# A change to a kernel

A Trainium2 kernel in raw Bass. Each change is traced through the code before it is run; then its result is given, and at the end why.

## The inputs

From the reference program:

~~~python
D_MODEL = 1024
BATCH = 1
SEQ = 256
DEPTH = 2
N_MIXERS = 2
N_A = (DEPTH + 1) // 2
N_B = DEPTH // 2
D_FF = 2816
LRU_WIDTH = D_MODEL
LRU_HEADS = 16
LRU_HEAD_DIM = LRU_WIDTH // LRU_HEADS
LRU_C = 8.0
CONV_WIDTH = 4
SG_WIDTH = D_MODEL
SG_HEADS = 8
SG_HEAD_DIM = SG_WIDTH // SG_HEADS
CHUNK = 128
NORM_EPS = 1e-6
N_META = 16
ATT_HEAD_DIM = 64
ATT_HEADS = D_MODEL // ATT_HEAD_DIM
ATT_KV_HEADS = ATT_HEADS // 8
ATT_WIDTH = ATT_HEADS * ATT_HEAD_DIM
ATT_KV_WIDTH = ATT_KV_HEADS * ATT_HEAD_DIM
WINDOW = 128
ATT_BLOCK = 128
ROT_DIM = ATT_HEAD_DIM // 4
ROPE_THETA = 500000.0
M_HEADS = 4
M_V_DIM = D_MODEL // M_HEADS
M_QK_DIM = M_V_DIM // 2
M_WIDTH = M_HEADS * M_V_DIM
M_QK_WIDTH = M_HEADS * M_QK_DIM
CHUNK_2 = 64
CONV_K = 4
MIX_WIDTH = ATT_WIDTH + M_WIDTH
SPLIT_SIZES = (ATT_WIDTH, ATT_KV_WIDTH, ATT_KV_WIDTH, ATT_WIDTH,
               M_QK_WIDTH, M_QK_WIDTH, M_WIDTH, M_HEADS, M_HEADS, M_WIDTH, M_WIDTH)
IN_WIDTH = sum(SPLIT_SIZES)
EPS = 1e-6
def setup_inputs(seed=0):
    out = dict(first_inputs(seed))
    for name, value in second_inputs(seed + 1).items():
        if name != "x":
            out[name + "_2"] = value
    return out
def setup_inputs(seed=0):
    import zlib
    import numpy as np
    out = dict(_drawn_inputs(seed))
    spreads = {}
    factors = {'rec_gate_a_b': 8.0,
     'rec_gate_x_b': 8.0,
     'sg_v_norm': 3.509,
     'norm_g_2': 8.0,
     'attn_q_norm_g_2': 8.0,
     'attn_k_norm_g_2': 8.0,
     'attn_sink_2': 8.0,
     'mlstm_conv_b_2': 46.096,
     'mlstm_b_i_2': 64.0,
     'mlstm_out_norm_g_2': 8.0}
    for name, (base, spread) in spreads.items():
        noise = np.random.default_rng([zlib.crc32(name.encode()), seed]).standard_normal(out[name].shape)
        drawn = base * np.exp(spread * noise) if base else spread * noise
        out[name] = __import__('jax').numpy.asarray(drawn.astype(out[name].dtype))
    for name, factor in factors.items():
        out[name] = (out[name] * factor).astype(out[name].dtype)
    return out
~~~

## The kernel

This version passes the check below. Parts that the changes do not touch are left out, as marked.

~~~python
import numpy as np
import concourse.bass as bass
from concourse import mybir
from contextlib import ExitStack
P = 128
D = 1024
NC8 = D // P
SEQ = 256
META = 16
L = META + SEQ
FF = 2816
NF = FF // P
DEPTH = 2
KU = 4
CU = 256
# ... lines 16 to 20 left out
ATT_H, DH, M_H, QK_D = 16, 64, 4, 128
# ... lines 22 to 24 left out
AW = 3 * P
LT = [(0, 128), (128, 256), (256, 272)]
NT = len(LT)
TAIL = 16
# ... lines 29 to 34 left out
_at = 0
for _n, _w in CONST_W.items():
    CONST_AT[_n] = _at
    _at += _w
CONST_ALL = _at
def constants():
# ... lines 41 to 48 left out
    c["tmask"][:] = NEG * hidden(2 * P + i[:, None] % TAIL, np.arange(L)[None])
    c["mmask"][:] = BIG * (i[None] < i[:, None])
    half = ROT // 2
    for h0 in (0, DH):
# ... lines 53 to 55 left out
    c["swap"][i, (i + DH) % P] = 1
    c["head_mean"][i, i // DH] = 1.0 / DH
# ... lines 58 to 60 left out
    for h0 in (0, DH):
# ... lines 62 to 64 left out
    for k in range(NC8 + 1):
        for e in range(2):
            c["sel"][2 * k + e, k * P + e * DH:k * P + (e + 1) * DH] = 1
    return np.concatenate([c[n] for n in CONST_W], 1)
PAR = {}
for _t, _rows in enumerate([
# ... lines 71 to 79 left out
def plan():
    units, pairs, phases = [], [], {}
    def phase(name, src, layer, rows, cols):
        ub, pb = len(units), len(pairs)
        for c0 in cols:
            ks = []
            k = 0
            while k < rows:
                n = min(KU, rows - k) if rows - k != 6 else 3
                ks.append((k, n))
                k += n
            pairs.append([(len(units) + j, k0, n) for j, (k0, n) in enumerate(ks)])
            units.extend((src, layer, k0, n, c0) for k0, n in ks)
        phases[name] = (ub, pb, len(cols))
# ... lines 94 to 112 left out
UNITS, PAIRS, PHASES = plan()
STREAM = ("kv", "mif", "aq", "mqk", "mv", "mo", "ag", "mg")
STREAM_UNITS = sum(2 * PHASES[n + "0"][2] for n in STREAM)
ITEMS = [(g, hd) for g in range(2) for hd in [None, *range(8 * g, 8 * g + 8)]]
VISITS = {u: [] for u in range(STREAM_UNITS)}
VISITS[4].append(("msq", 0))
for _c in range(8):
    VISITS[6 + 2 * (_c // 2)].append(("msq", _c + 1))
VISITS[13].append(("rs", 0))
# ... lines 122 to 135 stand in the diff
                attn_q_norm_g_2, attn_k_norm_g_2, attn_sink_2, mlstm_conv_w_2, mlstm_conv_b_2, mlstm_b_i_2,
                mlstm_b_f_2, mlstm_out_norm_g_2, w_out_2, out):
    fp32, fp32r = mybir.dt.float32, mybir.dt.float32r
    ALU, ACT = mybir.AluOpType, mybir.ActivationFunctionType
    MUL, ADD, SUB, MAX, MIN = ALU.mult, ALU.add, ALU.subtract, ALU.max, ALU.min
# ... lines 141 to 144 left out
    with ExitStack() as ctx:
        def sb(name, shape, dt=fp32):
            return ctx.enter_context(nc.sbuf_tensor(name, shape, dt))
        def sem(name):
            return ctx.enter_context(nc.semaphore(name))
# ... lines 150 to 159 left out
        ones = sb("ones", [P, P])
# ... lines 161 to 169 left out
        bank = [ctx.enter_context(nc.psum_tensor(f"bank{i}", [P, 512], fp32)) for i in range(8)]
# ... lines 171 to 198 left out
        mvt = region(3, D)
        prob = region(2, AW)
        score = region(2, MW)
        pt = region(2, AW)
        va_t = region(3, P)
# ... lines 204 to 207 left out
        qc = pt[:, :, 0:L]
# ... lines 209 to 213 left out
        den_s = region(8, 4)
# ... lines 215 to 217 left out
        n_sq = pt[:, :, 0:L]
        gate_x, gate_t = prob[:, :, 0:L], region(2)
# ... lines 220 to 226 left out
        w_loaded = [sem(f"w_loaded{i}") for i in range(RING)]
        hi_made = sem("hi_made")
        lo_made = sem("lo_made")
        unit_done = sem("unit_done")
        first_done = sem("first_done")
        tile_read = sem("tile_read")
        act_hi = sem("act_hi")
        act_ready = sem("act_ready")
        act_new = sem("act_new")
        silu_done = sem("silu_done")
        gate_scaled = sem("gate_scaled")
        par_loaded, con_loaded, x_loaded, blk_loaded, sg_loaded = (
            sem(n) for n in ("par_loaded", "con_loaded", "x_loaded", "blk_loaded", "sg_loaded"))
        ones_set, zero_set = sem("ones_set"), sem("zero_set")
        par_t, par_ready = sem("par_t"), sem("par_ready")
        xt_done, xt_read = sem("xt_done"), sem("xt_read")
        sq_done, sum_done, rms_done, rstd_ready = (sem(n) for n in ("sq_done", "sum_done", "rms_done", "rstd_ready"))
        pool_ch = sem("pool_ch")
        dch = sem("dch")
        ach = sem("ach")
        final_new, fin_sq = sem("final_new"), sem("fin_sq")
        conv_new, gates_mm, gates_sig, ax_new, mult2, mult_new, rec_gelu, rec_bx = (
            sem(n) for n in ("conv_new", "gates_mm", "gates_sig", "ax_new", "mult2", "mult_new", "rec_gelu", "rec_bx"))
        decay_e = sem("decay_e")
        decay_v = sem("decay_v")
        sg_gelu, sg_sum, sg_rms, ws_tr, vt_tr, vt_read, sg_mm, sg_read, ws_read, sg_rs, sg_sqs = (
            sem(n) for n in ("sg_gelu", "sg_sum", "sg_rms", "ws_tr", "vt_tr", "vt_read", "sg_mm", "sg_read", "ws_read",
                             "sg_rs", "sg_sqs"))
        qsq_new, msq_mm, rs_new, rt_mm, rt_read, rot_mm, qc_new, q_ready = (
            sem(n) for n in ("qsq_new", "msq_mm", "rs_new", "rt_mm", "rt_read", "rot_mm", "qc_new", "q_ready"))
        cos_ready, kx_mm, kx_read, k_swapped = sem("cos_ready"), sem("kx_mm"), sem("kx_read"), sem("k_swapped")
        tail_new = sem("tail_new")
        s_mm, s_max, s_exp, s_rec, s_prob, s_tr, s_pt, s_pv, s_out = (
            sem(n) for n in ("s_mm", "s_max", "s_exp", "s_rec", "s_prob", "s_tr", "s_pt", "s_pv", "s_out"))
# ... lines 261 to 266 stand in the diff
        gate_act = sem("gate_act")
        ot_tr, ot_read, stored = sem("ot_tr"), sem("ot_read"), sem("stored")
        block = ctx.enter_context(nc.Block())
        NORMS = ["in01", "rec_b", "in02", "in11", "sg_b", "in12", "final", "kv0", "kv1"]
        def xview(t, k, n):
# ... lines 272 to 282 left out
        def _(sp):
# ... lines 284 to 298 left out
            for n, src in (("attn_q_norm_g_2", attn_q_norm_g_2), ("attn_k_norm_g_2", attn_k_norm_g_2)):
                t, r, k = PAR[n]
                for e in range(2):
                    sp.dma_start(par_rows[r:r + k, t, e * DH:(e + 1) * DH], src).then_inc(par_loaded, 16)
            def load(U, src, wait):
                n = UNITS[U][3]
                if wait is not None:
# ... lines 306 to 322 left out
            def gate_up(name):
                ub, pb, _ = PHASES[name]
                src, l, _, _, _ = UNITS[ub]
                cols = dram[src][l].rearrange("(s k p) (f j n) -> s f j p k n", k=KU, p=P, f=2, n=CU)
                first = 1 if ub == 0 else 0
                def turn(i):
                    for j in range(4):
                        U = ub + j
                        wait = U - RING + 1 + 4 * i
                        load(U, cols[j % 2, j // 2, i], None if isinstance(i, int) and wait <= 0 else wait)
# ... lines 333 to 338 left out
            for dst, src in ((blocks_a, rec_gate_a_w), (blocks_x, rec_gate_x_w)):
                for e in range(2):
                    sp.dma_start(dst[e * DH:(e + 1) * DH, :, e * DH:(e + 1) * DH],
# ... lines 342 to 345 left out
            for l in range(DEPTH):
                heads = attn_sink_2[l].rearrange("(g c e) -> g e c", g=2, e=2)
                for g in range(2):
                    for e in range(2):
                        src = heads[g, e].rearrange("(c o) -> c o", o=1).broadcast_to((4, TAIL))
                        dst = sink_tail[e * DH:(e + 1) * DH, 2 * l + g:2 * l + g + 1]
                        for c in range(4):
                            sp.dma_start(dst[c * TAIL:(c + 1) * TAIL, :], src[c:c + 1, :].rearrange("c t -> t c")).then_inc(sg_loaded, 16)
            sp.dma_start(sinks[:, :], attn_sink_2.rearrange("(o l) h -> o (l h)", o=1).broadcast_to((P, DEPTH * ATT_H))).then_inc(sg_loaded, 16)
            for g, src in enumerate((mlstm_b_i_2, mlstm_b_f_2)):
# ... lines 356 to 382 left out
        def _(pe):
            mm = nc.tensor.matmul
            def unit(U, k0, n, pair, npair_off, xs, N, first, last, ready, off, tiles=2, wide_x=False):
# ... lines 386 to 388 left out
                for m in range(tiles):
# ... lines 390 to 393 left out
                    for j in range(n):
                        k = k0 + j
                        if m == 0 and ready is not None:
# ... lines 397 to 402 left out
                        mm(acc, wh, xh, start=first and j == 0, stop=False)
                        mm(acc, wh, xl, start=False, stop=False)
                        i_ = mm(acc, wl, xh, start=False, stop=last and j == n - 1)
# ... lines 406 to 411 left out
            def pair(pr, xs, N, ready=None, after=None, tiles=2, wide_x=False):
                us = units_of(pr)
                for j, (U, k0, n) in enumerate(us):
                    unit(U, k0, n, pr, 0, xs, N, j == 0, j == len(us) - 1, ready, 0, tiles, wide_x)
                    if after is not None:
                        after(j)
            xs, ys = (x_hi, x_lo), (y_hi, y_lo)
            def norm_sum(n, T0):
                pe.wait_ge(sq_done, n + 1)
                mm(bank[4][:, T0:L], ones[:, :], sumsq[:, T0:L], start=True, stop=True).then_inc(sum_done, 1)
            def in_phase(name, n, ready):
# ... lines 423 to 426 left out
                with pe.Fori(1, FF // CU) as i:
                    off_half[0] = 4 * i
                    for p in range(2):
                        us = units_of(pb + p)
                        for j, (U, k0, nk) in enumerate(us):
# ... lines 432 to 463 left out
            for c in range(NC8):
# ... lines 465 to 467 left out
                mm(bank[4 + c % 4][:, 0:SEQ], blocks_a[:, c, :], rec_x[:, c, :], start=True, stop=True)
                mm(bank[4 + c % 4][:, SEQ:2 * SEQ], blocks_x[:, c, :], rec_x[:, c, :], start=True,
# ... lines 470 to 490 left out
            for t in range(2):
                i_ = mm(bank[4][:, t:t + 1], sumsq[:, META + t * P:META + (t + 1) * P], ones[:, 0:1], start=True, stop=True)
# ... lines 493 to 503 left out
            for c in range(NC8):
# ... lines 505 to 508 left out
                for t in range(2):
                    i_ = mm(bank[4 + c % 4][:, t * P:(t + 1) * P], v_tok[:, t, c * P:(c + 1) * P], ws_t[:, c, :],
# ... lines 511 to 519 left out
            for l in range(DEPTH):
                I0 = len(ITEMS) * l
                def msq(c):
                    n = 9 * l + c
                    if c == 0:
                        pe.wait_ge(rms_done, 8 + l)
                        if l:
                            pe.wait_ge(m_hm, M_H * l)
                    pe.wait_ge(qsq_new, n + 1)
                    for t, (a, b) in enumerate(LT):
                        at = NR * t + 2 * c
                        i_ = mm(bank[4][0:b - a, at:at + 2], qsq[:, n % 2, a:b], cst("head_mean"), start=True, stop=True)
                    i_.then_inc(msq_mm, 1)
                def rt():
                    pe.wait_ge(rs_new, l + 1)
                    for t, (a, b) in enumerate(LT):
                        i_ = tr(bank[5][0:NR, a:b], norms[0:b - a, 3, NR * t:NR * (t + 1)], ident[0:b - a, 0:b - a])
                    i_.then_inc(rt_mm, 1)
                def rot(c):
# ... lines 539 to 549 left out
                    mm(x1[:, 0:L], rot_g[:, 0 if c else 1, :], src, start=True, stop=True)
                    at = CONST_AT["sel"] + c * P
                    mm(x2[:, 0:L], con[0:NR, at:at + P], r_t[0:NR, :], start=True, stop=True).then_inc(rot_mm, 1)
                def kx():
                    pe.wait_ge(q_ready, 9 * l + 2)
                    mm(bank[4][:, 0:L], cst("swap"), k_att, start=True, stop=True)
                    for t, (a, b) in enumerate(LT):
                        tr(bank[5][0:b - a, t * P:(t + 1) * P], v_att[:, a:b], ident)
                    pe.wait_ge(g_exp, l + 1)
                    for t, (a, b) in enumerate(LT):
                        for w, r in enumerate((3, 5)):
                            at = 3 * P + 8 * t + 4 * w
# ... lines 562 to 589 stand in the diff
                        if v == 0:
                            pe.wait_ge(q_ready, 9 * (l + 1))
                        else:
                            pe.wait_ge(s_max, n)
                        if hd is None:
                            pe.wait_ge(tail_new, 2 * l + g + 1)
                            rows = slice(g * DH, (g + 1) * DH)
                            i_ = mm(bank[4][:, 0:L], q_tail[rows, g, :], k_att[rows, :], start=True, stop=True)
                        else:
                            e = hd % 2
                            rows = slice(e * DH, (e + 1) * DH)
                            kk = k_att if g == e else k_swap
                            qh = q[rows, hd // 2, :]
# ... lines 603 to 614 stand in the diff
                                i_ = tr(bank[5][0:TAIL, 2 * P:3 * P], p[:, 2 * P:2 * P + TAIL], ident)
                            else:
                                i_ = tr(bank[5][:, j * P:(j + 1) * P], p[:, j * P:(j + 1) * P], ident)
                        i_.then_inc(s_tr, 1)
                def mvt_chunk(c):
# ... lines 620 to 623 left out
                    for t, (a, b) in enumerate(LT):
                        i_ = tr(bank[6][0:b - a, t * P:(t + 1) * P], mv[:, c, a:b], ident)
                    i_.then_inc(mt_tr, 1)
                def ml(hd, stage):
                    n = M_H * l + hd
                    if stage == 0:
                        if hd == 0:
                            pe.wait_ge(qk_new, NC8 * (l + 1))
# ... lines 632 to 639 stand in the diff
                            i_ = mm(bank[5][0:b - a, MOFF[t]:MOFF[t] + L - a], qk[:, 4 + hd, a:b], qk[:, hd, a:L],
                                    start=True, stop=True)
                        i_.then_inc(m_qk, 1)
                    if stage == 1:
                        pe.wait_ge(m_pt_new, n + 1)
                        if hd == 0:
                            pe.wait_ge(mt_read, NC8 * (l + 1))
                            pe.wait_ge(s_out, 10 * (l + 1))
                        else:
                            pe.wait_ge(m_hm, n)
                        for w in range(2):
                            for t, (a, b) in enumerate(LT):
                                at = (2 * hd + w) * P
                                mm(bank[6 + w][:, a:L], mvt[0:b - a, t, at:at + P], m_pt[0:b - a, MOFF[t]:MOFF[t] + L - a],
                                   start=t == 0, stop=t == 2)
                        for j, (ja, jb) in enumerate(LT):
                            for t, (a, b) in enumerate(LT[:j + 1]):
                                at = MOFF[t] + ja - a
                                i_ = mm(bank[4][0:jb - ja, 400 + j:401 + j], m_pt[0:b - a, at:at + jb - ja],
                                        ones[0:b - a, 0:1], start=t == 0, stop=t == j)
# ... lines 660 to 672 stand in the diff
                do = dict(msq=msq, rs=lambda n: None, rt=lambda n: rt(), rot=rot, kx=lambda n: kx(), att=att,
                          silu=lambda n: None, mvt=mvt_chunk, ml=lambda hs: ml(*hs))
                u = [0]
                def visits(j):
                    if l == 0 and u[0] == 1:
                        for c in range(NC8):
                            pe.wait_ge(fin_sq, c + 1)
                            i_ = mm(bank[4][:, 0:L], ones[:, :], mv[:, c, :], start=c == 0, stop=c == NC8 - 1)
# ... lines 681 to 683 left out
                    for kind, n in VISITS[u[0]]:
                        do[kind](n)
# ... lines 686 to 705 left out
        def _(act):
# ... lines 707 to 716 left out
            def split_x(dst, k, N, src, scale=None):
                if scale is None:
                    i_ = nc.scalar.copy(xview(dst, k, N), src)
                else:
                    i_ = activation(xview(dst, k, N), src, ACT.Copy, scale=scale)
# ... lines 722 to 728 left out
            def gate_turn(pb, ub, i, first=None):
# ... lines 730 to 732 left out
                if first is not None:
# ... lines 734 to 739 left out
                for m in range(2):
                    act.wait_ge(tile_read, 2 * pb + 2 + m + 1 + o4)
                    if isinstance(i, int):
                        dst = xview(y_hi, 2 * i + m, SEQ)
                    else:
                        dst = y_hi[:, bass.ds(i * (2 * SEQ) + m * SEQ, SEQ)]
                        act.wait_ge(tile_read, 1)
                    nc.scalar.copy(dst, ffn_h[:, m, :]).then_inc(act_hi, 1)
# ... lines 748 to 752 left out
            def out_phase(name, g, N=SEQ, T0=META, before=None):
                ub, pb, npairs = PHASES[name]
                for p in range(npairs):
                    for U, _, _ in units_of(pb + p):
                        split_w(U + LEAD)
                        if before is not None:
                            before()
                            before = None
                    for m in range(2):
                        c = 2 * p + m
                        act.wait_ge(tile_read, 2 * (pb + p) + m + 1)
                        if g is not None:
# ... lines 765 to 848 left out
            for l in range(DEPTH):
                I0 = len(ITEMS) * l
# ... lines 851 to 857 left out
                def att(v):
                    if v < len(ITEMS):
                        g, hd = ITEMS[v]
                        n = I0 + v
# ... lines 862 to 865 left out
                        s, pr = score[:, i, :], prob[:, i, :]
                        nm, den, es = att_s[:, 3 * i + 1, :], att_s[:, 3 * i + 2, :], att_s[:, 6 + i, :]
                        sink = sink_tail[:, 2 * l + g:2 * l + g + 1] if hd is None else sinks[:, l * ATT_H + hd:l * ATT_H + hd + 1]
                        activation(es[:, 0:2], nm[:, 0:2], ACT.Exp, bias=sink)
                        if hd is None:
                            i_ = activation(pr[:, 0:L], s[:, 0:L], ACT.Exp, bias=nm[:, 0:1], accum_out=den[:, 0:1])
                        else:
# ... lines 873 to 893 stand in the diff
                    act.wait_ge(mt_tr, NC8 * l + c + 1)
                    nc.scalar.copy(mvt[:, 0:2, c * P:(c + 1) * P], bank[6][:, 0:2 * P].rearrange("p (t n) -> p t n", n=P))
                    nc.scalar.copy(mvt[0:TAIL, 2, c * P:(c + 1) * P], bank[6][0:TAIL, 2 * P:3 * P]).then_inc(mt_read, 1)
                def ml(hd, stage):
                    n = M_H * l + hd
                    if stage == 0:
                        act.wait_ge(m_bc, n + 1)
                        if n:
                            act.wait_ge(m_pt_new, n)
                        def e(t, x0, x1, src):
                            a, b = LT[t]
                            return activation(m_arg[0:b - a, MOFF[t] + x0 - a:MOFF[t] + x1 - a], src, ACT.Exp, scale=-1.0,
                                              bias=g_tok[0:b - a, t, hd:hd + 1])
                        act.wait_ge(m_arg_new, n + 1)
                        e(0, P, L, bank[4][:, P:L])
                        e(1, 2 * P, L, bank[4][:, 2 * P:L])
                        for t, (a, b) in enumerate(LT):
                            i_ = e(t, a, b, m_arg[0:b - a, MOFF[t]:MOFF[t] + b - a])
                        i_.then_inc(m_exp_new, 1)
                    if stage == 1:
                        act.wait_ge(m_num, n + 1)
                        for w in range(2):
                            i_ = activation(n_sq[:, w, :], bank[6 + w][:, 0:L], ACT.Square)
                        i_.then_inc(m_sq, 1)
                    if stage == 3:
                        act.wait_ge(m_bb, n + 1)
                        if n:
                            act.wait_ge(m_hm, n)
                        nc.scalar.copy(s_b, bank[5][:, 0:L]).then_inc(m_sb, 1)
# ... lines 923 to 929 stand in the diff
                        k = c if ph == "ag" else NC8 + c
                        act.wait_ge(act_new, 16 + 16 * l + k + 1)
                        src = q if ph == "ag" else mv
                        i_ = nc.scalar.copy(y_hi[:, k * L + T0:(k + 1) * L], src[:, c, T0:L])
                        i_.then_inc(act_hi, 1)
                u = 0
                later = None
                for ph in STREAM:
                    pb = PHASES[f"{ph}{l}"][1]
                    for p in range(PHASES[f"{ph}{l}"][2]):
                        for j, (U, _, _) in enumerate(units_of(pb + p)):
                            split_w(U + LEAD)
                            if later:
                                gate_chunks(*later)
                                later = None
                            if u == 1 and l == 0 or u == 0 and l == 1:
                                root(7 + l, 0)
                            if j == 1:
# ... lines 948 to 966 left out
                                if ph in ("ag", "mg"):
# ... lines 968 to 971 left out
                                    later = (ph, p)
                            for kind, n in VISITS[u]:
                                do[kind](n)
                            u += 1
                out_phase(f"proj{l}", (lambda c: pcol("norm_g_2", NC8 + c)) if l == 0 else None, N=L, T0=0,
                          before=lambda: gate_chunks(*later))
        @block.gpsimd
        def _(pool):
            nc.gpsimd.memset(ones[:, :], 1.0)
# ... lines 981 to 985 left out
            TT = nc.gpsimd.tensor_tensor
            chain = [0]
            def link(i_):
                chain[0] += 1
                i_.then_inc(pool_ch, 1)
                pool.wait_ge(pool_ch, chain[0])
# ... lines 992 to 1038 left out
            for l in range(DEPTH):
                I0 = len(ITEMS) * l
                def att(v):
                    if 1 <= v <= len(ITEMS):
                        g, hd = ITEMS[v - 1]
                        n = I0 + v - 1
                        i = (v - 1) % 2
                        pr, rec = prob[:, i, :], att_s[:, 8 + i, :]
                        TS = nc.gpsimd.tensor_scalar
                        pool.wait_ge(s_rec, n + 1)
                        if hd is None:
# ... lines 1050 to 1053 left out
                def msq(c):
# ... lines 1055 to 1060 left out
                    if c == 0 and l:
                        pool.wait_ge(m_hm, M_H * l)
# ... lines 1063 to 1071 left out
                for u in range(STREAM_UNITS):
                    for kind, n in VISITS[u]:
                        if kind in ("att", "msq", "rot"):
                            dict(att=att, msq=msq, rot=rot)[kind](n)
# ... lines 1076 to 1078 left out
        def _(dve):
            V = nc.vector
            TT, TS, STT = V.tensor_tensor, V.tensor_scalar, V.scalar_tensor_tensor
            chain = [0]
            def link(i_):
                chain[0] += 1
                i_.then_inc(dch, 1)
                dve.wait_ge(dch, chain[0])
# ... lines 1087 to 1095 left out
            def split_x(dst_lo, dst_hi, k, N, src, count, scale=None):
                dve.wait_ge(act_hi, count + 1)
                hi = xview(dst_hi, k, N).bitcast(fp32)
                if scale is None:
                    i_ = TT(xview(dst_lo, k, N), src, hi, SUB)
                else:
                    i_ = STT(out=xview(dst_lo, k, N), in0=src, scalar=scale, in1=hi, op0=MUL, op1=SUB)
# ... lines 1103 to 1120 left out
            def scaled(pr, m, dst, N, T0, off=0):
                wait_tile(pr, m, off)
                TT(dst, tile(pr, m, N), rstd[:, T0:L], MUL).then_inc(tile_read, 1)
            def gate_turn(pb, ub, i, f, count, first=None):
# ... lines 1125 to 1128 left out
                if first is not None:
# ... lines 1130 to 1150 left out
            def out_phase(name, g, count, half=0.5, N=SEQ, T0=META, before=None):
                ub, pb, npairs = PHASES[name]
                for p in range(npairs):
                    for U, _, _ in units_of(pb + p):
                        split_w(U + LEAD)
                        if before is not None:
                            before()
                            before = None
                    for m in range(2):
                        c = 2 * p + m
                        wait_tile(pb + p, m)
                        STT(out=h[:, c, T0:L], in0=tile(pb + p, m, N), scalar=half, in1=h[:, c, T0:L], op0=MUL,
# ... lines 1163 to 1177 left out
            link(STT(out=decay[:, 0, :], in0=lam, scalar=-1.0, in1=lam, op0=MUL, op1=MIN))
            def log1p(dst, e, t0, t1, t2):
# ... lines 1180 to 1184 left out
                for k in (15, 13, 11, 9, 7, 5, 3):
                    link(STT(out=t2, in0=t2, scalar=1.0 / k, in1=t1, op0=ADD, op1=MUL))
                link(STT(out=t2, in0=t2, scalar=1.0, in1=t0, op0=ADD, op1=MUL))
                link(TS(dst, t2, 2.0, None, MUL))
# ... lines 1189 to 1202 left out
            for p in range(4):
# ... lines 1204 to 1209 left out
                for k in range(4):
                    for m in range(2):
# ... lines 1212 to 1215 left out
                        else:
                            i_ = STT(out=rec_x[:, c, :], in0=src, scalar=w, in1=rec_x[:, c, :], op0=MUL, op1=ADD)
# ... lines 1218 to 1228 left out
            def mult_square(c):
# ... lines 1230 to 1233 left out
                STT(out=rec_p[:, c, 0:SEQ], in0=t, scalar=2.0, in1=ffn_h[:, c % 2, :], op0=MUL, op1=MUL).then_inc(mult2, 1)
# ... lines 1235 to 1283 left out
            for c in range(NC8):
                dve.wait_ge(sg_mm, c + 1)
                for t in range(2):
                    i_ = STT(out=sg_s[:, c, t * P:(t + 1) * P], in0=bank[4 + c % 4][:, t * P:(t + 1) * P],
# ... lines 1288 to 1303 left out
            for c in range(NC8):
                STT(out=h[:, c, META:L], in0=h[:, c, META:L], scalar=pcol("final_norm", c), in1=rstd[:, META:L], op0=MUL,
# ... lines 1306 to 1309 left out
            def rsqrt(y, x, t):
# ... lines 1311 to 1313 left out
                for _ in range(3):
                    link(TT(t, y, y, MUL))
                    link(STT(out=t, in0=t, scalar=-0.5, in1=x, op0=MUL, op1=MUL))
                    link(STT(out=y, in0=t, scalar=1.5, in1=y, op0=ADD, op1=MUL))
            link(V.memset(norms[:, :, :], 1.0))
            link(V.memset(den_s[:, :, :], 1.0))
            link(V.memset(g_tok[:, :, :], 0.0))
            for l in range(DEPTH):
                I0 = len(ITEMS) * l
                narrow = l == DEPTH - 1
                T0 = META if narrow else 0
                def tables():
                    gq, gk = pcol("attn_q_norm_g_2", l), pcol("attn_k_norm_g_2", l)
                    sc = DH ** -0.5
# ... lines 1328 to 1333 left out
                def gates_in(pr):
                    wait_tile(pr, 1)
                    b0 = bank[(2 * pr) % 4]
                    if l:
                        dve.wait_ge(m_hm, M_H * l)
# ... lines 1339 to 1343 left out
                    STT(out=g_row[0:4, 1, :], in0=g_row[0:4, 0, :], scalar=-1.0, in1=g_row[0:4, 0, :], op0=MUL,
                        op1=MIN).then_inc(g_nx, 1)
                def forget_rows():
                    dve.wait_ge(g_e, l + 1)
                    log1p(g_row[0:4, 5, :], g_row[0:4, 2, :], g_row[0:4, 1, :], exp_b[0:4, :], m_b[0:4, :])
                    link(STT(out=g_row[0:4, 1, :], in0=g_row[0:4, 0, :], scalar=0.0, in1=g_row[0:4, 5, :], op0=MIN, op1=SUB))
# ... lines 1350 to 1354 left out
                def rs():
# ... lines 1356 to 1358 left out
                    link(TS(norms[0:TAIL, 0, W:W + NR], bank[4][0:TAIL, W:W + NR], EPS, None, ADD))
                    rsqrt(norms[:, 3, :], norms[:, 0, :], norms[:, 1, :])
                    V.tensor_copy(norms[:, 2, :], norms[:, 3, :]).then_inc(rs_new, 1)
                def rot(c):
                    n = 9 * l + c
                    x1, x2 = (bank[6], bank[7]) if c % 2 == 0 else (bank[4], bank[5])
                    dst = k_att if c == 0 else q[:, c - 1, :]
# ... lines 1366 to 1370 left out
                    TT(dst, t, x2[:, 0:L], MUL).then_inc(q_ready, 1)
                def kx():
                    dve.wait_ge(kx_mm, l + 1)
                    V.tensor_copy(va_t[:, 0:2, :], bank[5][:, 0:2 * P].rearrange("p (t n) -> p t n", n=P))
                    V.tensor_copy(va_t[0:TAIL, 2, :], bank[5][0:TAIL, 2 * P:3 * P])
                    V.tensor_copy(g_tok[:, 0:2, :], bank[5][:, 3 * P:3 * P + 16].rearrange("p (t n) -> p t n", n=8))
                    V.tensor_copy(g_tok[0:TAIL, 2, :], bank[5][0:TAIL, 3 * P + 16:3 * P + 24]).then_inc(kx_read, 1)
                def att(v):
                    if v == 0:
                        dve.wait_ge(q_ready, 9 * (l + 1))
                        for g in range(2):
                            for e in range(2):
                                i_ = V.tensor_copy(
                                    q_tail[g * DH:(g + 1) * DH, g, e * DH:(e + 1) * DH].rearrange("p (c t) -> p c t", t=TAIL),
                                    q[e * DH:(e + 1) * DH, 4 * g:4 * g + 4, 2 * P:L])
                            i_.then_inc(tail_new, 1)
                    if v < len(ITEMS):
                        g, hd = ITEMS[v]
                        n = I0 + v
                        i = v % 2
                        s, mx, nm = score[:, i, :], att_s[:, 3 * i, :], att_s[:, 3 * i + 1, :]
                        sink = sink_tail[:, 2 * l + g:2 * l + g + 1] if hd is None else sinks[:, l * ATT_H + hd:l * ATT_H + hd + 1]
# ... lines 1393 to 1395 left out
                        if hd is None:
                            link(V.tensor_tensor_reduce(s[:, 0:L], bank[4][:, 0:L], cst("tmask"), 1.0, sink, ADD, MAX, mx[:, 0:1]))
                        else:
                            am = cst("amask")
                            V.tensor_tensor_reduce(s[:, 0:P], bank[4][:, 0:P], am[:, 0:P], 1.0, sink, ADD, MAX, mx[:, 0:1])
# ... lines 1401 to 1409 stand in the diff
                                          bank[7][:, 0:DH].rearrange("p (c t) -> p c t", t=TAIL)).then_inc(s_out, 1)
                        elif hd % 2:
                            dve.wait_ge(s_pv, n + 1)
                            V.tensor_copy(q[:, hd // 2, 0:2 * P], bank[7][:, 0:2 * P]).then_inc(s_out, 1)
                def att_later(v):
                    if v < len(ITEMS):
                        i = v % 2
                        dve.wait_ge(s_exp, I0 + v + 1)
                        link(TT(att_s[:, 10 + i, 0:2], att_s[:, 3 * i + 2, 0:2], att_s[:, 6 + i, 0:2], ADD))
                        V.reciprocal(att_s[:, 8 + i, 0:2], att_s[:, 10 + i, 0:2]).then_inc(s_rec, 1)
                def conv(p):
                    for k in range(1, 4):
                        for m in range(2):
# ... lines 1423 to 1426 left out
                            i_ = STT(out=qk[:, c, :], in0=pre[:, m, k:k + L], scalar=w, in1=qk[:, c, :], op0=MUL, op1=ADD)
# ... lines 1428 to 1431 left out
                def ml(hd, stage):
                    n = M_H * l + hd
                    if stage == 0:
                        dve.wait_ge(m_bc, n + 1)
                        if n:
                            dve.wait_ge(m_pt_new, n)
                        for t, (a, b) in enumerate(LT):
                            i_ = TT(m_arg[0:b - a, MOFF[t]:MOFF[t] + b - a], bank[4][0:b - a, a:b],
                                    con[0:b - a, CONST_AT["mmask"]:CONST_AT["mmask"] + b - a], ADD)
                        i_.then_inc(m_arg_new, 1)
                def ml_later(hd, stage):
                    n = M_H * l + hd
                    small = ((slice(0, P), slice(0, 2)), (slice(0, TAIL), slice(2, 3)))
                    if stage == 0:
# ... lines 1446 to 1450 left out
                        STT(out=m_pt[:, 0:W01], in0=bank[5][:, 0:W01], scalar=QK_D ** -0.5, in1=m_arg[:, 0:W01], op0=MUL,
                            op1=MUL)
                        STT(out=m_pt[0:TAIL, W01:MW], in0=bank[5][0:TAIL, W01:MW], scalar=QK_D ** -0.5,
                            in1=m_arg[0:TAIL, W01:MW], op0=MUL, op1=MUL).then_inc(m_pt_new, 1)
                    if stage == 1:
                        dve.wait_ge(m_num, n + 1)
                        for r, c in small:
                            i_ = TS(den_s[r, 0, c], bank[4][r, 400 + c.start:400 + c.stop], -1.0, None, MUL)
# ... lines 1459 to 1473 stand in the diff
                        link(TT(den_s[:, 5, 0:3], den_s[:, 3, 0:3], den_s[:, 1, 0:3], MUL))
                        if n:
                            dve.wait_ge(m_bb, n)
                        for j, (a, b) in enumerate(LT):
                            i_ = TS(diag[0:b - a, j, 0:b - a], ident[0:b - a, 0:b - a], den_s[0:b - a, 5, j:j + 1], 0.25,
                                    MUL, MUL)
                        i_.then_inc(m_diag, 1)
                    if stage == 3:
                        dve.wait_ge(m_sb, n + 1)
                        for w in range(2):
                            c = 2 * hd + w
                            t = gate_x2[:, w, :]
                            i_ = STT(out=t, in0=bank[6 + w][:, 0:L], scalar=pcol("mlstm_out_norm_g_2", l * NC8 + c),
                                     in1=s_b, op0=MUL, op1=MUL)
                        link(i_)
                        for w in range(2):
                            c = 2 * hd + w
                            dve.wait_ge(gate_act, G0 + c + 1)
                            i_ = STT(out=mv[:, c, T0:L], in0=mv[:, c, T0:L], scalar=1.0, in1=gate_x2[:, w, T0:L], op0=ADD,
# ... lines 1493 to 1496 left out
                def gated(ph, p):
                    g = 1 if ph == "ag" else 2
                    for m in range(2):
                        dve.wait_ge(gate_act, G0 + 8 * g + 2 * p + m + 1)
                        i_ = STT(out=gate_x[:, m, T0:L], in0=gate_t[:, m, T0:L], scalar=1.0, in1=gate_x[:, m, T0:L], op0=ADD,
                                 op1=MUL)
                    link(i_)
                    for m in range(2):
                        c = 2 * p + m
                        if ph == "ag":
                            if m == 0:
                                dve.wait_ge(s_out, 10 * (l + 1))
                            i_ = STT(out=q[:, c, T0:L], in0=gate_x[:, m, T0:L], scalar=0.5, in1=q[:, c, T0:L], op0=MUL,
                                     op1=MUL)
                        else:
                            if m == 0:
                                dve.wait_ge(m_hm, M_H * l + p + 1)
                            i_ = TT(mv[:, c, T0:L], mv[:, c, T0:L], gate_x[:, m, T0:L], MUL)
                        i_.then_inc(act_new, 1)
                def gated_lo(ph, p):
                    for m in range(2):
# ... lines 1518 to 1520 left out
                        cols = slice(k * L + T0, (k + 1) * L)
                        src = q if ph == "ag" else mv
                        TT(y_lo[:, cols], src[:, c, T0:L], y_hi[:, cols].bitcast(fp32), SUB).then_inc(act_ready, 1)
                def nothing(n):
                    return None
                do = dict(msq=nothing, rs=lambda n: rs(), rt=nothing, rot=rot, kx=lambda n: kx(), att=att,
                          silu=nothing, mvt=nothing, ml=lambda hs: ml(*hs))
                do_later = dict(att=att_later, ml=lambda hs: ml_later(*hs))
                u = 0
                later, gate_later = [], None
                for ph in STREAM:
                    pb = PHASES[f"{ph}{l}"][1]
                    for p in range(PHASES[f"{ph}{l}"][2]):
                        pr = pb + p
                        for j, (U, _, _) in enumerate(units_of(pr)):
# ... lines 1536 to 1538 left out
                            for kind, n in later:
                                do_later[kind](n)
# ... lines 1541 to 1543 left out
                            later = []
# ... lines 1545 to 1574 left out
                                        scaled(pr, m, gate_x[:, m, T0:L], L - T0, T0)
                                    gate_later = (ph, p)
                            for kind, n in VISITS[u]:
                                for k_, n_ in later:
                                    do_later[k_](n_)
                                later = [(kind, n)] if kind in do_later else []
                                do[kind](n)
                            u += 1
                def rest():
                    gated(*gate_later)
                    gated_lo(*gate_later)
                out_phase(f"proj{l}", (lambda c: pcol("norm_g_2", NC8 + c)) if l == 0 else None,
                          SPLITS.get("x_kv1"), half=1.0, N=L - T0, T0=T0, before=rest)
            for g in range(4):
                t, c0 = g // 2, 4 * (g % 2)
                dve.wait_ge(ot_tr, g + 1)
                V.tensor_copy(orow[:, t, c0 * P:(c0 + 4) * P], bank[4 + g][:, :]).then_inc(ot_read, 1)
# ... lines 1592 to 1597 left out
def kernel(**inputs):
# ... lines 1599 to 1606 left out
    args = [nc.dram_tensor(n, a.shape, _mybir.dt.from_np(a.dtype), kind="ExternalInput").ap() for n, a in arrays.items()]
    for i, (shape, dtype) in enumerate(_OUTS):
        args.append(nc.dram_tensor(f"out_{i}_dram", shape, _mybir.dt.from_np(_np.dtype(dtype)), kind="ExternalOutput").ap())
# ... lines 1610 to 1612 left out
~~~

## The check

Each version is built for the chip and then run in the instruction-level simulator with its race detector on. The run must end, and the outputs must be finite and agree with the reference within bounds. A version can fail by a data race, a semaphore race, a deadlock, NaN or inf, wrong values, a read of memory that it has not written, or a refusal by the build. The simulator fills memory that was never written with NaN and refuses most reads of bytes that still belong to an earlier tile.

## Change 1, to the kernel above

~~~diff
--- before.py
+++ after.py
@@ -122,14 +122,16 @@
 VISITS[14].append(("rt", 0))
 for _u, _cs in ((15, [0]), (16, [1, 2]), (17, ["kx", 3]), (18, [4, 5]), (19, [6, 7, 8])):
     VISITS[_u] += [("kx", 0) if c == "kx" else ("rot", c) for c in _cs]
-for _v in range(len(ITEMS) + 2):
-    VISITS[20 + _v * 16 // (len(ITEMS) + 2)].append(("att", _v))
-VISITS[21].append(("silu", 0))
+for _p in range(4):
+    VISITS[14 + 2 * _p].insert(0, ("silu", _p))
+ATT_STEPS = len(ITEMS) + 3
+for _v in range(ATT_STEPS):
+    VISITS[20 + _v * 16 // ATT_STEPS].append(("att", _v))
 for _c in range(8):
     VISITS[22 + 2 * (_c // 2)].append(("mvt", _c))
 for _h in range(M_H):
-    for _s in range(4):
-        VISITS[35 + 4 * _h + _s].append(("ml", (_h, _s)))
+    for _s, _at in enumerate((0, 2, 3, 5)):
+        VISITS[min(35 + 4 * _h + _at, STREAM_UNITS - 1)].append(("ml", (_h, _s)))
 def build_stack(nc: bass.Bass, consts, x, ffn1_norm, ffn1_w_in, ffn1_w_out, mix_norm, ffn2_norm, ffn2_w_in, ffn2_w_out,
                 rec_w_in, rec_conv_w, rec_conv_b, rec_gate_a_w, rec_gate_a_b, rec_gate_x_w, rec_gate_x_b, rec_lambda,
                 rec_w_out, sg_w_in, sg_v_norm, sg_w_s, sg_b_s, sg_w_out, final_norm, meta_2, norm_g_2, w_in_2,
@@ -261,6 +263,7 @@
         g_nx, g_e, g_cm, g_exp = (sem(n) for n in ("g_nx", "g_e", "g_cm", "g_exp"))
         tap0, conv2_new, qk_new = sem("tap0"), sem("conv2_new"), sem("qk_new")
         mt_tr, mt_read = sem("mt_tr"), sem("mt_read")
+        ms_read = sem("ms_read")
         m_bc, m_qk, m_arg_new, m_exp_new, m_pt_new, m_num, m_sq, m_den, m_ms, m_diag, m_bb, m_sb, m_hm = (
             sem(n) for n in ("m_bc", "m_qk", "m_arg_new", "m_exp_new", "m_pt_new", "m_num", "m_sq", "m_den", "m_ms",
                              "m_diag", "m_bb", "m_sb", "m_hm"))
@@ -562,28 +565,6 @@
                             i_ = tr(bank[5][0:b - a, at:at + 4], g_row[0:4, r, a:b], ident[0:4, 0:4])
                     i_.then_inc(kx_mm, 1)
                 def att(v):
-                    if v >= 2:
-                        g, hd = ITEMS[v - 2]
-                        n = I0 + v - 2
-                        vc = slice(g * DH, (g + 1) * DH)
-                        p = pt[:, v % 2, :]
-                        pe.wait_ge(s_pt, n + 1)
-                        if hd is None:
-                            if n > 0:
-                                pe.wait_ge(s_out, (n // 9) * 5)
-                            for e in range(2):
-                                o, cols = bank[7][e * DH:(e + 1) * DH, 0:DH], slice(e * DH, (e + 1) * DH)
-                                mm(o, va_t[:, 0, vc], p[:, 0:P][:, cols], start=True, stop=False)
-                                mm(o, va_t[:, 1, vc], p[:, P:2 * P][:, cols], start=False, stop=False)
-                                i_ = mm(o, va_t[0:TAIL, 2, vc], p[0:TAIL, 2 * P:3 * P][:, cols], start=False, stop=True)
-                        else:
-                            e = hd % 2
-                            if e == 0:
-                                pe.wait_ge(s_out, (n // 9) * 5 + 1 + (n % 9 - 1) // 2)
-                            o = bank[7][e * DH:(e + 1) * DH, :]
-                            mm(o[:, 0:2 * P], va_t[:, 0, vc], p[:, 0:2 * P], start=True, stop=False)
-                            i_ = mm(o[:, P:2 * P], va_t[:, 1, vc], p[:, 2 * P:3 * P], start=False, stop=True)
-                        i_.then_inc(s_pv, 1)
                     if v < len(ITEMS):
                         g, hd = ITEMS[v]
                         n = I0 + v
@@ -603,12 +584,34 @@
                             mm(bank[4][:, 0:P], qh[:, 0:P], kk[rows, 0:P], start=True, stop=True)
                             i_ = mm(bank[4][:, P:3 * P], qh[:, P:2 * P], kk[rows, 0:2 * P], start=True, stop=True)
                         i_.then_inc(s_mm, 1)
-                    if 1 <= v <= len(ITEMS):
-                        g, hd = ITEMS[v - 1]
-                        n = I0 + v - 1
-                        p = prob[:, (v - 1) % 2, :]
+                    if v >= 3:
+                        g, hd = ITEMS[v - 3]
+                        n = I0 + v - 3
+                        vc = slice(g * DH, (g + 1) * DH)
+                        p = pt[:, (v - 3) % 2, :]
+                        pe.wait_ge(s_pt, n + 1)
+                        if hd is None:
+                            if n > 0:
+                                pe.wait_ge(s_out, (n // 9) * 5)
+                            for e in range(2):
+                                o, cols = bank[7][e * DH:(e + 1) * DH, 0:DH], slice(e * DH, (e + 1) * DH)
+                                mm(o, va_t[:, 0, vc], p[:, 0:P][:, cols], start=True, stop=False)
+                                mm(o, va_t[:, 1, vc], p[:, P:2 * P][:, cols], start=False, stop=False)
+                                i_ = mm(o, va_t[0:TAIL, 2, vc], p[0:TAIL, 2 * P:3 * P][:, cols], start=False, stop=True)
+                        else:
+                            e = hd % 2
+                            if e == 0:
+                                pe.wait_ge(s_out, (n // 9) * 5 + 1 + (n % 9 - 1) // 2)
+                            o = bank[7][e * DH:(e + 1) * DH, :]
+                            mm(o[:, 0:2 * P], va_t[:, 0, vc], p[:, 0:2 * P], start=True, stop=False)
+                            i_ = mm(o[:, P:2 * P], va_t[:, 1, vc], p[:, 2 * P:3 * P], start=False, stop=True)
+                        i_.then_inc(s_pv, 1)
+                    if 2 <= v <= len(ITEMS) + 1:
+                        g, hd = ITEMS[v - 2]
+                        n = I0 + v - 2
+                        p = prob[:, v % 2, :]
                         pe.wait_ge(s_prob, n + 1)
-                        if v >= 2:
+                        if v >= 3:
                             pe.wait_ge(s_pt, n)
                         for j in range(3):
                             if hd is None and j == 2:
@@ -632,8 +635,7 @@
                             pe.wait_ge(s_max, I0 + len(ITEMS))
                             pe.wait_ge(s_pt, I0 + len(ITEMS))
                         else:
-                            pe.wait_ge(m_diag, n)
-                            pe.wait_ge(m_sb, n)
+                            pe.wait_ge(ms_read, n)
                         mm(bank[4][:, 0:L], ident[0:4, hd:hd + 1].broadcast_to((4, P)), g_row[0:4, 4, :], start=True,
                            stop=True).then_inc(m_bc, 1)
                         for t, (a, b) in enumerate(LT):
@@ -660,13 +662,16 @@
                         i_.then_inc(m_num, 1)
                     if stage == 2:
                         pe.wait_ge(m_sq, n + 1)
+                        pe.wait_ge(m_den, n + 1)
                         for j, (a, b) in enumerate(LT):
                             for w in range(2):
-                                i_ = mm(bank[5][0:b - a, 408 + j:409 + j], n_sq[:, w, a:b], ones[:, 0:1], start=w == 0,
+                                i_ = mm(bank[4][0:b - a, 408 + j:409 + j], n_sq[:, w, a:b], ones[:, 0:1], start=w == 0,
                                         stop=w == 1)
                         i_.then_inc(m_ms, 1)
                     if stage == 3:
                         pe.wait_ge(m_diag, n + 1)
+                        if hd < M_H - 1:
+                            pe.wait_ge(m_pt_new, n + 2)
                         for j, (a, b) in enumerate(LT):
                             i_ = mm(bank[5][:, a:b], ones[0:b - a, :], diag[0:b - a, j, 0:b - a], start=True, stop=True)
                         i_.then_inc(m_bb, 1)
@@ -873,21 +878,21 @@
                             activation(pr[:, 0:P], s[:, 0:P], ACT.Exp, bias=nm[:, 0:1], accum_out=den[:, 0:1])
                             i_ = activation(pr[:, P:AW], s[:, P:AW], ACT.Exp, bias=nm[:, 1:2], accum_out=den[:, 1:2])
                         i_.then_inc(s_exp, 1)
-                    if 1 <= v <= len(ITEMS):
-                        g, hd = ITEMS[v - 1]
-                        n = I0 + v - 1
+                    if 2 <= v <= len(ITEMS) + 1:
+                        g, hd = ITEMS[v - 2]
+                        n = I0 + v - 2
                         act.wait_ge(s_tr, n + 1)
-                        if v >= 3:
+                        if v >= 4:
                             act.wait_ge(s_pv, n - 1)
-                        dst = pt[:, (v - 1) % 2, :]
+                        dst = pt[:, v % 2, :]
                         if hd is None:
                             nc.scalar.copy(dst[:, 0:2 * P], bank[5][:, 0:2 * P])
                             i_ = nc.scalar.copy(dst[0:TAIL, 2 * P:AW], bank[5][0:TAIL, 2 * P:AW])
                         else:
                             i_ = nc.scalar.copy(dst, bank[5][:, 0:AW])
                         i_.then_inc(s_pt, 1)
-                def silu():
-                    for c in range(NC8):
+                def silu(p):
+                    for c in (2 * p, 2 * p + 1):
                         act.wait_ge(conv2_new, NC8 * l + c + 1)
                         activation(qk[:, c, :], qk[:, c, :], ACT.Silu).then_inc(qk_new, 1)
                 def mvt_chunk(c):
@@ -923,7 +928,7 @@
                 def nothing(n):
                     return None
                 do = dict(msq=nothing, rs=nothing, rt=lambda n: rt(), rot=nothing, kx=lambda n: kx(), att=att,
-                          silu=lambda n: silu(), mvt=mvt_chunk, ml=lambda hs: ml(*hs))
+                          silu=silu, mvt=mvt_chunk, ml=lambda hs: ml(*hs))
                 def gate_chunks(ph, p):
                     for m in range(2):
                         c = 2 * p + m
@@ -1401,9 +1406,9 @@
                             link(V.tensor_tensor_reduce(s[:, P:AW], bank[4][:, P:AW], am[:, P:AW], 1.0, sink, ADD, MAX,
                                                         mx[:, 1:2]))
                         TS(nm[:, 0:2], mx[:, 0:2], -1.0, None, MUL).then_inc(s_max, 1)
-                    if v >= 2:
-                        g, hd = ITEMS[v - 2]
-                        n = I0 + v - 2
+                    if v >= 3:
+                        g, hd = ITEMS[v - 3]
+                        n = I0 + v - 3
                         if hd is None:
                             dve.wait_ge(s_pv, n + 1)
                             V.tensor_copy(q[:, 4 * g:4 * g + 4, 2 * P:L],
@@ -1459,15 +1464,17 @@
                         link(i_)
                         for r, c in small:
                             i_ = TT(den_s[r, 0, c], bank[4][r, 400 + c.start:400 + c.stop], den_s[r, 0, c], MAX)
-                        link(i_)
+                        i_.then_inc(m_den, 1)
+                        dve.wait_ge(m_den, n + 1)
                         link(TT(den_s[:, 0, 0:3], den_s[:, 0, 0:3], g_tok[:, :, 4 + hd], MAX))
                         link(V.reciprocal(den_s[:, 1, 0:3], den_s[:, 0, 0:3]))
                     if stage == 2:
                         dve.wait_ge(m_ms, n + 1)
                         for r, c in small:
-                            i_ = STT(out=den_s[r, 2, c], in0=bank[5][r, 408 + c.start:408 + c.stop], scalar=1.0 / 256,
+                            i_ = STT(out=den_s[r, 2, c], in0=bank[4][r, 408 + c.start:408 + c.stop], scalar=1.0 / 256,
                                      in1=den_s[r, 1, c], op0=MUL, op1=MUL)
-                        link(i_)
+                        i_.then_inc(ms_read, 1)
+                        dve.wait_ge(ms_read, n + 1)
                         link(TT(den_s[:, 2, 0:3], den_s[:, 2, 0:3], den_s[:, 1, 0:3], MUL))
                         link(TS(den_s[:, 2, 0:3], den_s[:, 2, 0:3], EPS, None, ADD))
                         rsqrt(den_s[:, 3, 0:3], den_s[:, 2, 0:3], den_s[:, 4, 0:3])
~~~

### Trace

1. The diff in order.
 - VISITS: `silu` is split over units 14, 16, 18, 20. Attention gets 21 steps. The `ml` stages sit at offsets 0, 2, 3, 5, clamped to `STREAM_UNITS - 1`.
 - New semaphore `ms_read`.
 - PE `att`: PV moves to item v-3 and the transpose to v-2 (banks 7 and 5, `pt`, `prob`).
 - PE `ml`: stage 0 waits `ms_read`. Stage 2 waits `m_den` and writes bank 4 columns 408 to 410. Stage 3 also waits `m_pt_new`.
 - ACT: the `pt` copy moves to item v-2, and `silu(p)` does two chunks.
 - DVE: the output copy moves to item v-3, `m_den` and `ms_read` replace two links, and the mean square is read from bank 4.

2. Schedule numbers. kv and mif give one pair each, and the other six phases give four each (1024 / 256). That is 26 pairs, so `STREAM_UNITS` is 52, units 0 to 51. Attention: v=0 at 20, v=10 at 27, v=19 at 34, v=20 at 35. `ml`: head 0 at 35, 37, 38, 40; head 1 at 39, 41, 42, 44; head 2 at 43, 45, 46, 48; head 3 at 47, 49, 50 and min(52, 51) = 51. The last stage was at 50 before.

3. Do the attention slots agree? Item m uses `pt[m % 2]`. ACT writes `pt[:, v % 2]` for v-2 and PE reads `(v - 3) % 2`. At v=4, ACT fills slot 0 for item 2 after `s_pv >= n - 1`, which is item 0's PV, done by PE at step 3. At v=20 PE does PV of item 17, ACT does nothing, and DVE copies item 17. Slots and counts match.

4. Is bank 5 free for each transpose? At v=3, item 1 waits `s_pt >= 1`, item 0's copy. PV of an even head waits `s_out` for the earlier pair. DVE copies item m-1 at step m+2 and PE needs it at step m+3. No cycle appears.

5. Is `prob[:, v % 2]` overwritten by exp(v) before item v-2 is transposed? Formerly ACT's step v-1 had waited for that transpose; now it waits only for item v-3. Lines 862 to 865, where ACT's own waits for the slot stand, are left out. If a wait on `s_tr` stands there, PE reaches that transpose at step v without needing exp(v). This stays undecided.

6. Is `gate_x`, an alias of `prob`, written too early? Its first scaled write comes in the ag phase, from unit 36. DVE has by then waited `s_pv` for item 17 at unit 35, and PE issued its last transpose before that PV. The Trainium skill's TensorE page says matmuls complete in program order. Closed by that wait.

7. `silu(0)` at unit 14 waits `conv2_new >= 2`. The mqk pair 0 occupies units 12 and 13. The call of `conv` is in left-out lines, so its exact place is not visible; nothing printed makes it depend on a later silu.

8. Banks 4 and 5 in `ml`. Stage 2 writes bank 4 at 408 after `m_den`, which follows both DVE reads at 400. Stage 0 of head 1 at unit 39 waits `ms_read >= 1`, which follows DVE's reads at 408. Each j column runs start then accumulate back to back; per the PSUM page of the Trainium skill a start clears the bank's bits but not its data, so finished columns stay. Bank 4 is ordered.

9. Stage 3 of head 0 at unit 40 writes bank 5, where head 1's scores lie. It waits `m_pt_new >= 2`, DVE's read of them. DVE runs `ml_later(1, 0)` at the start of unit 40, and its inputs come from unit 39, so there is no cycle. Head 2's stage 0 at 43 overwrites bank 5 after PE stage 1 of head 1 waited `m_hm >= 1`, which follows `m_sb`. Closed by `pe.wait_ge(m_hm, n)`.

10. Does `diag` survive? `ml_later(1, 2)` waits `m_bb >= 1`, given by PE at unit 40. Deferred stage 2 of head 1 runs at unit 43, so the count is reachable.

11. The clamp. DVE defers `ml` work: `later = [(kind, n)] if kind in do_later else []`, and then `do[kind](n)`. DVE's direct `ml` has a body only for stage 0. Stage 3, which forms the `mv` result, is in `ml_later`. A deferred item runs either at the head of the next unit (`for kind, n in later: do_later[kind](n)`) or before the next visit in the same unit.

12. By hand for head 3: stage 2 visits unit 50 and its later part runs at the head of unit 51. Stage 3 is then visited in unit 51, the only entry there. `later` becomes `[("ml", (3, 3))]`, `do` does nothing, `u += 1`, and the loops over p and ph end. Is the entry flushed afterwards? The next printed lines are contiguous: `u += 1`, `def rest():`, `gated(*gate_later)`, `gated_lo(*gate_later)`, then `out_phase`. None touches `later`. The next layer starts with `later, gate_later = [], None`, discarding it. With the old unit 50, the head of unit 51 did flush it. The final deferred stage is never emitted.

13. Consequence. `rest()` calls `gated("mg", 3)`, which in layer 0 executes `dve.wait_ge(m_hm, M_H * l + p + 1)`, that is `m_hm >= 4`. Each head's stage 3 supplies one increment: this wait needs one per head, and PE's `pe.wait_ge(m_hm, n)` agrees. The heads 0, 1, 2 give 3. The fourth increment belongs to the missing instructions, and the waiting engine is the one that would have issued them, so DVE stops there. PE and ACT then starve in the proj phase for splits and `act_ready`.

14. Weighing. The missing `ml_later(3, 3)` is certain on every schedule and blocks layer 0 at its end. The `prob` reuse of step 5 comes earlier in time but rests on left-out lines. The printed code supports a hang at `m_hm >= 4` as the forecast.

Verdict before the run: it deadlocks (chance of passing: 4 in 100).

### Result

The version deadlocked.

~~~text
DeadlockException: Deadlock detected!
simulate(): machine quiescent with 55 timeline(s) still parked — deadlock:
  core 0 I-11613: parked on SemWait { wait: SyncWait { sync_type: semaphore, id: 111, ant_name: Some("act_new"), wait_mode: sem_ge_imm, wait_value: Some(31), wait_reg: None }, receive_overhead_ns: 8 }
  core 0 I-12738: parked on SemWait { wait: SyncWait { sync_type: semaphore, id: 108, ant_name: Some("tile_read"), wait_mode: sem_ge_imm, wait_value: Some(309), wait_reg: None }, receive_overhead_ns: 35 }
  core 0 I-15084: parked on SemWait { wait: SyncWait { sync_type: semaphore, id: 199, ant_name: Some("m_hm"), wait_mode: sem_ge_imm, wait_value: Some(4), wait_reg: None }, receive_overhead_ns: 7 }
[cut]
~~~

## Trying a fix

Step 12 found it: the clamp puts stage 3 of head 3 in unit 51, after DVE's last flush. Step 13's `m_hm` 4 is DVE's `gated("mg", 3)`; `act_new` 31 is ACT's `gate_chunks`, 16 + 14 + 1. The `tile_read` 309 owner is unprinted; the message is cut.

~~~diff
--- before.py
+++ after.py
@@ -132,5 +132,5 @@
 for _h in range(M_H):
     for _s, _at in enumerate((0, 2, 3, 5)):
-        VISITS[min(35 + 4 * _h + _at, STREAM_UNITS - 1)].append(("ml", (_h, _s)))
+        VISITS[min(35 + 4 * _h + _at, STREAM_UNITS - 2)].append(("ml", (_h, _s)))
 def build_stack(nc: bass.Bass, consts, x, ffn1_norm, ffn1_w_in, ffn1_w_out, mix_norm, ffn2_norm, ffn2_w_in, ffn2_w_out,
                 rec_w_in, rec_conv_w, rec_conv_b, rec_gate_a_w, rec_gate_a_b, rec_gate_x_w, rec_gate_x_b, rec_lambda,
~~~

Only head 3's last stage moves, from unit 51 to 50, behind its stage 2. DVE then emits `ml_later(3, 2)` between the two visits and `ml_later(3, 3)` at the head of unit 51, before `rest`. PE's wait for `m_diag` and ACT's for `m_bb` now fall in unit 50, and their producers precede them without a cycle. Layer 1 or a left-out line may still hide a race, but layer 0's attention already ran. Chance of passing: 85 in 100.

The patched version passed the check.

The pass bears out the cause: with the last stage in unit 50, the head of unit 51 emits its deferred part, and both layers finish. It does not confirm every left-out wait, and the patched version was not run on a chip. The patch cures the fault. It gives up the one-unit gap that the clamp of change 1 had left between the last two stages of head 3. Draining `later` after the unit loop would be another place.

## Why change 1 failed

The deciding rule comes from the code: DVE emits an entry of `later` only at the head of a following unit or before a further visit, so the last unit may not end with a deferred stage. The old schedule kept this rule with its last stage in unit 50. A chip would hang too (not run), since no instruction supplies the increment.

The trace in hindsight. Step 12 decided the case by finding no flush of `later` after unit 51, and step 13 named the wait that shows it. Step 13 is less exact about ACT: it is held by `act_new` in `gate_chunks`, not by `act_ready`. Step 5 rested on left-out lines about `prob`; the patched version keeps the same attention order and passes with the race detector on, so the simulator finds that reuse ordered, likely by an unseen wait, and the chip is not settled by that. Step 7 left the place of `conv` open; the same pass shows that the split `silu` does not deadlock there.

To carry over. When a change moves or clamps a visit in a schedule whose work is deferred to the next slot, check by hand that the last slot's deferred entry is still emitted, and that the engine that emits it does so before its own first wait that needs the increment.
